# A change to a kernel

A Trainium2 kernel in Tile. Each change is traced through the code before it is run; then its result is given, and at the end why.

## The inputs

From the reference program:

~~~python
D_MODEL = 1024
BATCH = 1
SEQ = 512
DEPTH = 1
PLE_DIM = 256
CONV_WIDTH = 1024
CONV_K = 3
N_HEADS = 4
QK_DIM = 1024
V_DIM = 2048
DK = QK_DIM // N_HEADS
DV = V_DIM // N_HEADS
CHUNK = 64
EPS = 1e-6
SPLIT_SIZES = (CONV_WIDTH, CONV_WIDTH, CONV_WIDTH, CONV_WIDTH,
               QK_DIM, QK_DIM, V_DIM, V_DIM, V_DIM, N_HEADS, N_HEADS,
               D_MODEL, D_MODEL)
N_IN = sum(SPLIT_SIZES)
SPLIT_POINTS = tuple(int(s) for s in np.cumsum(SPLIT_SIZES)[:-1])
kernel_name = "hybrid_shortconv_mlstm_gated_merge"
_drawn_inputs = setup_inputs
def setup_inputs(seed: int = 0) -> dict:
    key = jax.random.key(seed)
    ks = jax.random.split(key, 16)
    nrm = jax.random.normal
    f32 = jnp.float32
    x = nrm(ks[0], (BATCH, SEQ, D_MODEL), f32)
    p = nrm(ks[1], (DEPTH, BATCH, SEQ, PLE_DIM), f32)
    g_mix = 1.0 + 0.02 * nrm(ks[2], (DEPTH, D_MODEL), f32)
    w_in = nrm(ks[3], (DEPTH, D_MODEL, N_IN), f32) * D_MODEL ** -0.5
    conv_w = nrm(ks[4], (DEPTH, CONV_K, CONV_WIDTH), f32) * CONV_K ** -0.5
    conv_b = 0.02 * nrm(ks[5], (DEPTH, CONV_WIDTH), f32)
    w_a_out = nrm(ks[6], (DEPTH, CONV_WIDTH, D_MODEL), f32) * CONV_WIDTH ** -0.5
    gb_noise = 0.1 * nrm(ks[7], (DEPTH, 2 * N_HEADS), f32)
    f_offset = jnp.concatenate([jnp.zeros((N_HEADS,), f32), jnp.linspace(3.0, 6.0, N_HEADS, dtype=f32)])
    b_gates = gb_noise + f_offset
    g_head = 1.0 + 0.02 * nrm(ks[8], (DEPTH, V_DIM), f32)
    w_b_out = nrm(ks[9], (DEPTH, V_DIM, D_MODEL), f32) * V_DIM ** -0.5
    w_o = nrm(ks[10], (DEPTH, D_MODEL, D_MODEL), f32) * D_MODEL ** -0.5
    g_ple = 1.0 + 0.02 * nrm(ks[11], (DEPTH, D_MODEL), f32)
    w_ple_gate = nrm(ks[12], (DEPTH, D_MODEL, D_MODEL), f32) * D_MODEL ** -0.5
    w_ple = nrm(ks[13], (DEPTH, PLE_DIM, D_MODEL), f32) * PLE_DIM ** -0.5
    g_final = 1.0 + 0.02 * nrm(ks[14], (D_MODEL,), f32)
    return {"x": x, "p": p, "g_mix": g_mix, "w_in": w_in, "conv_w": conv_w,
            "conv_b": conv_b, "w_a_out": w_a_out, "b_gates": b_gates,
            "g_head": g_head, "w_b_out": w_b_out, "w_o": w_o, "g_ple": g_ple,
            "w_ple_gate": w_ple_gate, "w_ple": w_ple, "g_final": g_final}
def setup_inputs(seed=0):
    import zlib
    import numpy as np
    out = dict(_drawn_inputs(seed))
    spreads = {}
    factors = {'g_mix': 4.185,
     'conv_b': 44.696,
     'g_head': 64.0,
     'g_ple': 64.0,
     'g_final': 8.251,
     'p': 8.0,
     'w_ple_gate': 8.0,
     'w_ple': 8.0}
    for name, (base, spread) in spreads.items():
        noise = np.random.default_rng([zlib.crc32(name.encode()), seed]).standard_normal(out[name].shape)
        drawn = base * np.exp(spread * noise) if base else spread * noise
        out[name] = __import__('jax').numpy.asarray(drawn.astype(out[name].dtype))
    for name, factor in factors.items():
        out[name] = (out[name] * factor).astype(out[name].dtype)
    return out
~~~

## The kernel

This version passes the check below. Parts that the changes do not touch are left out, as marked.

~~~python
from collections import deque
from contextlib import ExitStack
import concourse.bass as bass
import concourse.tile as tile
from concourse import mybir
from concourse.masks import make_identity
from concourse._compat import with_exitstack
F32 = mybir.dt.float32
F32R = mybir.dt.float32r
AF = mybir.ActivationFunctionType
ALU = mybir.AluOpType
P = 128
S = 512
NT = S // P
D = 1024
KT = D // P
PLE = 256
NH = 4
DK = 256
DV = 512
EPS = 1e-6
NEG = -1e30
XA, BA, CA, ZA = 0, 1024, 2048, 3072
Q, K, V, O, ZB = 4096, 5120, 6144, 8192, 10240
IG, GA, GB = 12288, 12296, 13320
HC = 4
HH = HC // 2
CW = 512
NRAW = 4
@with_exitstack
def hybrid_block(ctx, tc, x, p, g_mix, w_in, conv_w, conv_b, w_a_out, b_gates, g_head,
# ... lines 32 to 34 left out
    ET = mybir.EngineType
    ctx.enter_context(tc.manual_schedule(engines={ET.PE, ET.Activation, ET.DVE, ET.Pool}))
    const = ctx.enter_context(tc.tile_pool(name="const", bufs=1))
    wraw = ctx.enter_context(tc.tile_pool(name="wraw", bufs=NRAW))
    wsplit = ctx.enter_context(tc.tile_pool(name="wsplit", bufs=2))
    ps_mm = ctx.enter_context(tc.tile_pool(name="ps_mm", bufs=4, space=bass.MemoryType.PSUM))
    ps_x = ctx.enter_context(tc.tile_pool(name="ps_x", bufs=4, space=bass.MemoryType.PSUM))
    dram = ctx.enter_context(tc.tile_pool(name="dram", bufs=1, space=bass.MemoryType.DRAM))
    def open_pool(name, bufs=1, **kw):
        c = tc.tile_pool(name=name, bufs=bufs, reuse_waits="tile", **kw)
        return c, c.__enter__()
    def close(*cs):
        for c in cs:
            c.__exit__(None, None, None)
# ... lines 49 to 55 left out
    H2 = S // 2
    def chunk(view, k0, pieces):
        got, pos = [], 0
        for c, n in pieces:
            got.append((view[:, k0:k0 + HC, c:c + n], slice(0, HC), slice(pos, pos + n)))
            pos += n
        chunks.append(got)
        return len(chunks) - 1
    def block(view, pieces, halves=(0, HC)):
        for k0 in halves:
            operands.append((chunk(view, k0, pieces), []))
    def pair(view, p1, p2, on_dve=0):
        where = ((p1, 0), (p1, HC), (p2, HC), (p2, 0)) if on_dve == 2 else ((p1, 0), (p1, HC), (p2, 0), (p2, HC))
        b11, b21, b12, b22 = (chunk(view, k, p) for p, k in where)
        if on_dve == 2:
            b12, b22 = b22, b12
        e2, e3 = (dve if on_dve >= n else None for n in (2, 1))
        t3 = [(b12, b22, e3)]
        operands.extend([(b11, [(b11, b12, None)]), (b21, [] if e3 else t3), (b11, [(b11, b22, e2)]),
                         (b22, t3 if e3 else []), (b11, [(b11, b21, e2)]), (b12, []), (b11, [])])
# ... lines 76 to 108 left out
    for i, (r, add) in enumerate(operands):
        last_use[r] = i
        for to, c, eng in add:
# ... lines 112 to 115 left out
    raws, splits, pieces, active, fresh = {}, {}, deque(), [], []
    def load_raw(between=None):
        i = state["raw"]
        state["raw"] += 1
        raws[i] = spare[i] if i in spare else wraw.tile([P, HC, CW], F32, name=f"wraw{i}", tag="wraw")
        for src, ks, cs in chunks[i]:
            nc.sync.dma_start(raws[i][:, ks, cs], src)
            if between:
                between = between()
        if i in begun:
            active.append(begin_sum(i))
    def add_chunk(to, c, ks):
        for src, _, cs in chunks[c]:
            nc.gpsimd.dma_start(raws[to][:, ks, cs], src[:, ks, :], accum_op=ALU.add)
    def begin_sum(i):
        yield
        yield
        for h in range(2):
            add_chunk(i, begun[i], slice(HH * h, HH * h + HH))
    def load_free():
        while state["raw"] < len(chunks):
            i = state["raw"]
            if (spare[i] is None) if i in spare else (sum(c not in spare for c in raws) >= NRAW):
                break
            load_raw()
    def split_tiles(i, h):
        parts = [wsplit.tile([P, HH, CW], F32R, name=f"w{u}{i}{h}", tag=f"w{u}{h}", align_bytes=256)
                 for u in ("hi", "lo")]
        splits.setdefault(i, []).append(parts)
        return raws[operands[i][0]][:, HH * h:HH * h + HH, :], *parts
    def split_half(i, h, e_lo=None):
        t, hi, lo = split_tiles(i, h)
        act.activation(hi, t, AF.Copy)
        (e_lo or dve).tensor_tensor(lo, t, hi.bitcast(F32), ALU.subtract)
        ks = slice(HH * h, HH * h + HH)
        for to, c, eng in operands[i][1]:
            if eng is not None:
                eng.tensor_tensor(raws[to][:, ks, :], raws[to][:, ks, :], raws[c][:, ks, :], ALU.add)
            else:
                add_chunk(to, c, ks)
        if h == 1:
            done(i)
    def done(i):
        for c in [c for c in raws if last_use[c] == i]:
            del raws[c]
        load_free()
    def queue_split():
        i = state["split"]
        if i < len(operands):
            state["split"] = i + 1
            pieces.extend((i, h) for h in range(2))
    def next_operand(follow=True):
        i = state["use"]
        state["use"] += 1
        while pieces:
            split_half(*pieces.popleft())
        if follow:
            queue_split()
        got = splits.pop(i)
        return [[got[kt // HH][u][:, kt % HH, :] for kt in range(HC)] for u in range(2)]
    def tick():
        new = [g for g in fresh if not next(g, True)]
        fresh.clear()
        if pieces:
            split_half(*pieces.popleft())
        active[:] = [g for g in active if not next(g, True)] + new
    def step(*some):
        tick()
        fresh.extend(g for g in some if g is not None)
    def drain():
        while active or fresh:
            tick()
    def mm3(ps, a, b, first, last, **kw):
        pe.matmul(ps, lhsT=a[0], rhs=b[0], start=first, stop=False, **kw)
        pe.matmul(ps, lhsT=a[0], rhs=b[1], start=False, stop=False, **kw)
        pe.matmul(ps, lhsT=a[1], rhs=b[0], start=False, stop=last, **kw)
    def cut(hi, lo, src, scale=None):
        if scale is None:
            act.activation(hi, src, AF.Copy)
            dve.tensor_tensor(lo, src, hi.bitcast(F32), ALU.subtract)
        else:
            act.activation(hi, src, AF.Copy, scale=scale)
            dve.scalar_tensor_tensor(lo, src, scale, hi.bitcast(F32), ALU.mult, ALU.subtract)
    def newton(e, a, r):
        dve.tensor_tensor(e, a, r, ALU.mult)
        dve.tensor_tensor(e, e, r, ALU.mult)
        dve.tensor_scalar(e, e, -0.5, 1.5, ALU.mult, ALU.add)
    ident = const.tile([P, P], F32, name="ident")
    make_identity(nc, ident)
    cmask = const.tile([P, P], F32, name="cmask")
# ... lines 206 to 208 left out
    mhalf = const.tile([P, NT], F32, name="mhalf")
    pool.memset(mhalf, -0.5)
    ones = const.tile([P, 1], F32, name="ones")
    dve.memset(ones, 1.0)
    nmr = const.tile([64, S], F32R, name="nmr", align_bytes=256)
    pool.memset(nmr.bitcast(F32), 0.0)
    sel = const.tile([64, NH, P], F32R, name="sel", align_bytes=256)
    pool.memset(sel.bitcast(F32), 0.0)
    ple_d = dram.tile([P, NT, D], F32, name="ple_d")
    yt_d = [dram.tile([P, 2, HC, H2], F32, name=f"yt_d{h}") for h in range(NH)]
    qk_d = {h: dram.tile([P, 4, S], F32, name=f"qk_d{h}") for h in (1, 3)}
    sg_d = [dram.tile([P, NT, CW], F32, name=f"sg_d{g}") for g in range(4)]
    z_d = {h: dram.tile([P, NT, DV], F32, name=f"z_d{h}") for h in (1, 3)}
    hn_ctx, hnp = open_pool("hn", side="right")
    hn_hi = hnp.tile([P, KT, S], F32R, name="hn_hi", align_bytes=256)
    hn_lo = hnp.tile([P, KT, S], F32R, name="hn_lo", align_bytes=256)
    hn = (hn_hi, hn_lo)
    hs_ctx, hsp = open_pool("hs", side="right")
    hs = {i: [hsp.tile([P, HC, H2], F32R, name=f"hs{i}{u}", align_bytes=256) for u in range(2)] for i in (1, 0, 3, 2)}
    tp_ctx, tp = open_pool("temps")
    def temp(tag, name=None, dt=F32):
        return tp.tile([P, S], dt, name=name or tag, tag=tag, bufs={"c": 3}.get(tag, 2))
    order = ["ma", "mb"]
    def bank(m, tag=None):
        return ps_mm.tile([P, S], F32, name="mm", tag=tag or order[m // 2], bufs=2)
    def block_fm(post=None):
        pss = [None] * 4
        for c in range(2):
            w = next_operand()
            for m in range(4):
                if c == 0:
                    pss[m] = bank(m)
                for kt in range(HC):
                    mm3(pss[m], [u[kt][:, m * P:(m + 1) * P] for u in w], [u[:, c * HC + kt, :] for u in hn],
                        c == 0 and kt == 0, c == 1 and kt == HC - 1)
                step(post(m, pss[m]) if c == 1 else None)
    def block_tm(lhs, post):
        pss = [None] * NT
        for c, (parts, k0) in enumerate(lhs):
            w = next_operand()
            for t in range(NT):
                if c == 0:
                    pss[t] = bank(t)
                for kt in range(HC):
                    mm3(pss[t], [u[:, k0 + kt, t * P:(t + 1) * P] for u in parts], [u[kt] for u in w],
                        c == 0 and kt == 0, c == len(lhs) - 1 and kt == HC - 1)
                step(post(t, pss[t]) if c == len(lhs) - 1 else None)
    def strassen(lhs, sink, fm=False, groups=1, place=None, at_once=False):
        acc, bb, cc, sn, sv = ([None, None] for _ in range(5))
        def product(j, banks, tag, task):
            for g in range(groups):
                w = next_operand()
                x = lhs[j * groups + g]
                for i in range(2):
# ... lines 263 to 273 left out
                    step(task(i) if g == groups - 1 else None)
        def snap(to, i, tag, src, scale):
            to[i] = temp(tag)
            act.activation(to[i], src, AF.Copy, scale=scale)
        def out(u, v, op, n, t):
            c = place(n, t) if place else temp("c")
            dve.tensor_tensor(c, u, v, op)
            return c
        def t1(i):
            snap(sn, i, "s", acc[i], 1.0)
            yield
        def t2(i):
            c = out(sn[i], bb[i], ALU.add, 0, i)
            yield
            yield from sink(0, i, c)
        def t3(i):
            snap(sv, i, "v", cc[i], 1.0)
            yield
        def t5(i):
            snap(sn, i, "s", acc[i], -1.0)
            c = out(sn[i], cc[i], ALU.subtract, 1, i)
            yield
            yield from sink(1, i, c)
        def t6(i):
            snap(sn, i, "s", acc[i], -1.0)
            c = out(sn[i], sv[i], ALU.subtract, 1, 2 + i)
            if not at_once:
                yield
            yield from sink(1, 2 + i, c)
# ... lines 303 to 311 left out
    def sink_conv(c, u, v, ya, ct):
# ... lines 313 to 316 left out
        def taps(f):
            to = v[:, part[f]]
            dve.tensor_scalar(to, u[:, f, 2:], w[f][2], None, ALU.mult)
            for j in range(2):
                dve.scalar_tensor_tensor(to, u[:, f, j:j + H2], w[f][j], to, ALU.mult, ALU.add)
        def put(src, h):
            if not ya:
                ya.extend(hp.tile([P, KT, S], F32R, name=f"ya{i}", tag=t, align_bytes=256) for i, t in enumerate(("qk", "vv")))
            to = [t[:, c:c + 2, h * H2:(h + 1) * H2] for t in ya]
            src = src.rearrange("p (f s) -> p f s", f=2)
            act.activation(to[0], src, AF.Copy)
            yield
            dve.tensor_tensor(to[1], src, to[0].bitcast(F32), ALU.subtract)
        def split(t):
            return t.rearrange("p (f s) -> p f s", f=2)
        def first(i, src):
            if i == 0:
                held["x"] = src
                return
            dve.memset(u[:, :, :2], 0.0)
            dve.tensor_tensor(u[:, :, 2:], split(held["x"]), split(src), ALU.mult)
            for f in range(2):
                yield
                taps(f)
        def second(i, src):
            if i == 0:
                for f in range(2):
                    dve.scalar_tensor_tensor(v[:, part[f]], v[:, part[f]], b[f], src[:, part[f]], ALU.add, ALU.mult)
                return
            z = temp("e", "cz")
            act.activation(z, src, AF.Sigmoid)
            dve.tensor_tensor(v, v, src, ALU.mult)
            yield
            dve.tensor_tensor(v, v, z, ALU.mult)
            yield
            yield from put(v, 0)
        def third(i, src):
            if i == 0:
                held["b"] = src
                return
            z = temp("e", "cz")
            act.activation(z, src, AF.Sigmoid)
            g = held["g"] = ct[0]
            dve.tensor_tensor(g, held["b"], src, ALU.mult)
            yield
            dve.tensor_tensor(g, g, z, ALU.mult)
        def fourth(i, src):
            if i == 0:
                held["x"] = ct[1]
                act.activation(held["x"], src, AF.Copy)
                yield
                return
            dve.tensor_copy(u[:, :, :2], u[:, :, H2:])
            dve.tensor_tensor(u[:, :, 2:], split(held["x"]), split(src), ALU.mult)
            g = held["g"]
# ... lines 372 to 377 left out
            yield
            yield from put(g, 1)
        def sink(n, t, src):
            yield from ((first, fourth), (second, third))[n][t // 2](t % 2, src)
        return sink
    start_ctx, sp = open_pool("start")
    pin = sp.tile([P, NT, PLE], F32, name="pin", tag="hsf0", align_bytes=256)
# ... lines 385 to 388 left out
    raws[0] = wraw.tile([P, HC, CW], F32, name="wraw0", tag="wraw")
    def load_ple(n):
        for src, ks, cs in chunks[0][2 * n:2 * n + 2]:
            nc.sync.dma_start(raws[0][:, ks, cs], src)
# ... lines 393 to 395 left out
    def keep_warm(n):
        for _ in range(n):
            pe.matmul(warm, lhsT=hn_lo[:, 0, :P], rhs=hn_lo[:, 0, :], start=True, stop=True)
    keep_warm(6)
    pT = [sp.tile([P, 2, S], F32R, name=f"pT{i}", tag="pT" if i else "hsf1", align_bytes=256) for i in range(2)]
    wg = sp.tile([P, KT, P], F32R, name="wg", align_bytes=256)
    prow = sp.tile([64, P], F32, name="prow")
    wg_raw = sp.tile([P, KT, 2 * NH], F32, name="wg_raw")
    bg = sp.tile([NH, 2], F32, name="bg")
    ss = sp.tile([P, NT], F32, name="ss")
    tmp = [sp.tile([P, NT], F32, name=f"rtmp{i}") for i in range(3)]
    ples = [temp(u, f"ple{i}") for i, u in enumerate("cccessvv")]
    xin = sp.tile([P, NT, D], F32, name="xin", tag="xin")
    hnf = sp.tile([P, KT, S], F32, name="hnf")
    sq = hnf[:, 0:2, :].rearrange("p k s -> p (k s)")
    x_v = x[0].rearrange("(t p) d -> p t d", p=P)
    for i in range(2):
# ... lines 413 to 416 left out
    load_raw()
    nc.gpsimd.dma_start(prow[0:8, :], g_mix[0].rearrange("(c p) -> c p", p=P))
    nc.gpsimd.dma_start(prow[8:32, :], conv_w[0].rearrange("j (c p) -> (j c) p", p=P))
    nc.gpsimd.dma_start(prow[32:40, :], conv_b[0].rearrange("(c p) -> c p", p=P))
    nc.gpsimd.dma_start(prow[40:56, :], g_head[0].rearrange("(c p) -> c p", p=P))
    nc.gpsimd.dma_start(prow[56:64, :], g_ple[0].rearrange("(c p) -> c p", p=P))
    nc.gpsimd.dma_start(wg_raw, w_in_v[:, :, IG:IG + 2 * NH])
    nc.gpsimd.dma_start(bg, b_gates[0].rearrange("(g h) -> h g", g=2))
    prm = const.tile([P, 64], F32, name="prm")
    gm = prm[:, 0:8]
# ... lines 427 to 431 left out
    def turn_p(k):
        pt = bank(k)
        for t in range(NT):
            pe.transpose(pt[:, t * P:(t + 1) * P], pin[:, t, k * P:(k + 1) * P], ident)
        return pt
    def square_x(t):
        act.activation(sq, xin[:, t, :], AF.Square, accum_out=ss[:, t:t + 1])
    def power_x(t):
        dve.tensor_scalar(tmp[0][:, t:t + 1], ss[:, t:t + 1], 1.0 / D, EPS, ALU.mult, ALU.add)
        pool.tensor_tensor(tmp[1][:, t:t + 1], tmp[0][:, t:t + 1], mhalf[:, :1], ALU.pow)
    def scale_x(t):
        a, r, e = (u[:, t:t + 1] for u in tmp)
        dve.scalar_tensor_tensor(e, r, a, r, ALU.mult, ALU.mult)
        dve.tensor_scalar(e, e, -0.5, 1.5, ALU.mult, ALU.add)
        dve.tensor_scalar(xin[:, t, :], xin[:, t, :], r, e, ALU.mult, ALU.mult)
    def turn_x(k):
        pt = ps_x.tile([P, S], F32, name="pt", tag="x")
        for t in range(NT):
            pe.transpose(pt[:, t * P:(t + 1) * P], xin[:, t, k * P:(k + 1) * P], ident)
        cut(hn_hi[:, k, :], hn_lo[:, k, :], pt, gm[:, k:k + 1])
    def join_x(k):
        dve.tensor_tensor(hnf[:, k:k + 2, :], hn_hi[:, k:k + 2, :].bitcast(F32), hn_lo[:, k:k + 2, :].bitcast(F32), ALU.add)
    def keep_ple(t, n, ps, on_dve=False):
        u = ples[4 * n + t]
        if on_dve:
            dve.tensor_copy(u, ps)
        else:
            act.activation(u, ps, AF.Copy)
    for h in range(2):
        split_tiles(0, h)
    def split_quarter(q, e_lo):
        hi, lo = (u[:, q % HH, :] for u in splits[0][q // HH])
        raw = raws[0][:, q, :]
        act.activation(hi, raw, AF.Copy)
        e_lo.tensor_tensor(lo, raw, hi.bitcast(F32), ALU.subtract)
    def quarter(q):
        hi, lo = (u[:, q % HH, :] for u in splits[0][q // HH])
        return hi, lo, raws[0][:, q, :]
    def low(hi, lo, src):
        dve.tensor_tensor(lo, src, hi.bitcast(F32), ALU.subtract)
    ptp = turn_p(0)
    dve.tensor_copy(pT[0][:, 0, :], ptp)
    hi, lo, raw = quarter(0)
    act.activation(hi, raw, AF.Copy)
    low(pT[0][:, 0, :], pT[1][:, 0, :], ptp)
    low(hi, lo, raw)
# ... lines 478 to 489 left out
    def ple_part(ps, n, k, t):
        mm3(ps, [u[:, k, t * P:(t + 1) * P] for u in pT], [whi[2 * n + k], wlo[2 * n + k]], k == 0, k == 1)
    pss = [ps_x.tile([P, S], F32, name="mmp", tag="x") for t in range(NT)]
    for i, (a, b) in enumerate(((pT[0], whi), (pT[1], whi), (pT[0], wlo))):
        for t in range(NT):
            pe.matmul(pss[t], lhsT=a[:, 0, t * P:(t + 1) * P], rhs=b[0], start=i == 0, stop=False)
    for t in range(NT):
        ple_part(pss[t], 0, 1, t)
    power_x(0)
    keep_ple(0, 0, pss[0], True)
    power_x(1)
    for hi, lo, raw in quarters:
        act.activation(hi, raw, AF.Copy)
        low(hi, lo, raw)
    keep_ple(1, 0, pss[1])
# ... lines 505 to 516 left out
    pt = ps_x.tile([P, S], F32, name="pt", tag="x")
# ... lines 518 to 530 left out
        src = wg_raw[:, :, g * NH:(g + 1) * NH]
# ... lines 532 to 536 left out
    for n in range(2):
        for t in range(NT):
            nc.sync.dma_start(ple_d[:, t, n * CW:(n + 1) * CW], ples[4 * n + t])
    load_free()
    pss = [bank(m) for m in range(4)]
# ... lines 542 to 544 left out
    for h in range(2):
        for m in range(4):
            for kt in range(HH):
                mm3(pss[m], [u[:, kt, m * P:(m + 1) * P] for u in w[h]], [u[:, h * HH + kt, :] for u in hn],
                    h == 0 and kt == 0, False)
            if h == 0:
                turn_x(HC + m)
# ... lines 552 to 555 left out
    def left():
        a11, a12 = (hnf[:, c * HC:(c + 1) * HC, :H2] for c in range(2))
        a21, a22 = (hnf[:, c * HC:(c + 1) * HC, H2:] for c in range(2))
        hsf = [sp.tile([P, HC, H2], F32, name=f"hsf{i}", tag=f"hsf{i}", align_bytes=256) for i in range(2)]
        yield
# ... lines 561 to 566 left out
        low = None
        for i, src, scale in ((0, hsf[0], 1.0), (3, a12, 1.0), (1, hsf[1], -1.0), (2, a21, 1.0)):
            act.activation(hs[i][0], src, AF.Copy, scale=scale)
            if low:
                dve.scalar_tensor_tensor(*low)
            low = (hs[i][1], src, scale, hs[i][0].bitcast(F32), ALU.mult, ALU.subtract)
            yield
        dve.scalar_tensor_tensor(*low)
    hq = [[u[:, c * HC:(c + 1) * HC, v * H2:(v + 1) * H2] for u in hn] for c, v in ((0, 0), (1, 0), (1, 1))]
    hn_lhs = [hq[0], hq[1], hs[0], hs[3], hs[1], hs[2], hq[2]]
    def keep_qk(m, ps, wait=None):
        u = temp("eevv"[m], "qk_s")
        act.activation(u, ps, AF.Copy)
        if wait is None:
            nc.gpsimd.dma_start(qk_d[1][:, m, :], u)
        else:
            wait.append(u)
        yield
    rows = sp.tile([NH, 8, S], F32, name="rows", tag="xin")
    li, lf, la, u1, off, bcf, ul0f, mxf = (rows[:, i, :] for i in range(8))
    bc, ul0, mx, lfv = (u.rearrange("h (t l) -> h t l", l=P) for u in (bcf, ul0f, mxf, lf))
    PAIR = {(j, t): t * (t + 1) // 2 + j for t in range(NT) for j in range(t + 1)}
    ul = rows[:, 2:5, :].rearrange("h a b -> h (a b)").rearrange("h (n s) -> h n s", s=P)
    mrow = lf
    carry = const.tile([NH, NT], F32, name="carry")
    def gate_rows():
# ... lines 593 to 598 left out
        act.activation(la, lf, AF.Abs)
        act.activation(la, la, AF.Exp, scale=-1.0)
        yield
        dve.tensor_scalar(u1, la, 1.0, None, ALU.add)
# ... lines 603 to 612 left out
        yield
        act.activation(ul[:, 0, :], ul0[:, 0, :], AF.Copy)
        for t in range(1, NT):
            n0, n1 = PAIR[(0, t - 1)], PAIR[(0, t)]
            act.activation(ul[:, n1:n1 + t, :], ul[:, n0:n0 + t, :], AF.Identity, bias=bc[:, t - 1, P - 1:P])
            act.activation(ul[:, n1 + t, :], ul0[:, t, :], AF.Copy)
        for t in range(NT):
            if t == 0:
# ... lines 621 to 625 left out
            if t % 2:
                yield
        act.activation(nmr[0:NH], mxf, AF.Copy, scale=-1.0)
        dve.scalar_tensor_tensor(mrow, mxf, -1.0, bcf, ALU.mult, ALU.subtract)
        yield
        ptc = ps_x.tile([P, S], F32, name="ptc", tag="x")
# ... lines 632 to 636 left out
        yield
        act.activation(colsb, ptc[:, :56], AF.Copy)
    colsb = const.tile([P, 56], F32, name="colsb")
    enm = const.tile([P, NT, NH], F32, name="enm")
    cols = const.tile([P, 8, NT], F32, name="cols")
    w = next_operand()
    psg = ps_x.tile([P, S], F32, name="psg", tag="x")
    for k in range(KT):
        pe.matmul(psg, lhsT=wg[:, k, :], rhs=hn_hi[:, k, :], start=k == 0, stop=False)
        pe.matmul(psg, lhsT=wg[:, k, :], rhs=hn_lo[:, k, :], start=False, stop=k == KT - 1)
    active.append(gate_rows())
    active.append(left())
    for m in range(4):
        for kt in range(HC):
            mm3(pss[m], [u[kt][:, m * P:(m + 1) * P] for u in w], [u[:, HC + kt, :] for u in hn],
                False, kt == HC - 1)
        step(keep_qk(m, pss[m]))
    def sink_gate(g):
        def sink(n, t, src):
            sg = temp("e", "sg") if n == 0 and t > 1 else src
            act.activation(sg, src, AF.Sigmoid)
            nc.scalar.dma_start(sg_d[g + n][:, t, :], sg)
            yield
        return sink
    qk_0 = []
    block_fm(lambda m, ps: keep_qk(m, ps, qk_0))
    drain()
    close(start_ctx)
    POFF = [0, 512, 896, 1152]
    T0 = [0, 128, 256, 384]
    def ptile(u, j, t):
        a = POFF[j] + (t - j) * P
        return u[:, a:a + P]
    def turn(h, y):
        yc = hp.tile([P, 2, 2, HC, H2], F32, name="yc", tag="vv", align_bytes=256)[:, 0]
        pts = {}
        for i in range(3):
            for v in range(2 * i - 2, 2 * i) if i else ():
                act.activation(yc[:, :, v, :], pts[v].rearrange("p (h s) -> p h s", h=2), AF.Copy,
                               scale=gh[:, 4 * h + v:4 * h + v + 1])
            for v in range(2 * i, 2 * i + 2) if i < 2 else ():
                pts[v] = ps_x.tile([P, S], F32, name="pty", tag="x")
                for t in range(NT):
                    pe.transpose(pts[v][:, t * P:(t + 1) * P], y[:, t, v * P:(v + 1) * P], ident)
            if i < 2:
                yield
        nc.gpsimd.dma_start(yt_d[h], yc)
    def qk_tile():
        both = hp.tile([P, 2, 4, S], F32R, name="qk", tag="qk", align_bytes=256)
        return [both[:, i] for i in range(2)]
    def recut(h, qk):
        for _ in range(7):
            yield
        raw = hp.tile([P, 2, 4, S], F32, name="qk_raw", tag="vv", align_bytes=256)[:, 0]
# ... lines 691 to 700 left out
    def scores(h, qk, pr, pp, done):
# ... lines 702 to 709 left out
        pnb = ps_x.tile([P, S], F32, name="pnb", tag="x")
        pe.matmul(pnb, lhsT=sel[:, h, :], rhs=nmr, start=True, stop=True)
        yield
        negb = hq2.tile([P, S], F32, name="negb")
        act.activation(negb, pnb, AF.Copy)
        negd = hq2.tile([P, NT, P], F32, name="negd")
        dve.tensor_tensor(negd, negb.rearrange("p (t l) -> p t l", l=P),
# ... lines 717 to 720 left out
        for k in range(NT + 3):
            if k < NT:
                t0 = min(T0[k], 256)
                sc[k] = ps_x.tile([P, S], F32, name="sc", tag="x")
                for d in range(2):
                    mm3(sc[k][:, t0:S], [u[:, 2 + d, k * P:(k + 1) * P] for u in qk],
                        [u[:, d, t0:S] for u in qk], d == 0, d == 1)
                e[k] = temp("e")
                for t in range(k, NT):
                    c = 4 * PAIR[(k, t)] + h
                    src = negd[:, t, :] if t == k else negb[:, t * P:(t + 1) * P]
                    act.activation(e[k][:, t * P:(t + 1) * P], src, AF.Exp, bias=colsb[:, c:c + 1])
            sl = {j: slice(POFF[j], POFF[j] + S - T0[j]) for j in range(k - 3, k) if 0 <= j < NT}
            if k - 2 in sl:
                act.activation(pr[0][:, sl[k - 2]], pp[:, sl[k - 2]], AF.Copy)
            if k - 3 in sl:
                dve.tensor_tensor(pr[1][:, sl[k - 3]], pp[:, sl[k - 3]], pr[0][:, sl[k - 3]].bitcast(F32), ALU.subtract)
            if k - 1 in sl:
                j = k - 1
                dve.scalar_tensor_tensor(pp[:, sl[j]], sc[j][:, T0[j]:], DK ** -0.5, e[j][:, T0[j]:], ALU.mult, ALU.mult)
            if k - 3 in sl and k - 3 > 0:
                pool.tensor_tensor(pp[:, T0[k - 3]:S], pp[:, T0[k - 3]:S], pp[:, sl[k - 3]], ALU.add)
            yield
            if k == NT:
                done()
    def head(h, qk):
        vv = []
        def sink_qk(n, t, src):
            fs, ps = slice(2 * (t % 2), 2 * (t % 2) + 2), slice(t // 2 * H2, (t // 2 + 1) * H2)
            src = src.rearrange("p (f s) -> p f s", f=2)
            if n == 1:
                nc.gpsimd.dma_start(qk_d[h + 1][:, fs, ps], src)
                return
            if not qk:
                qk.extend(qk_tile())
            cut(*[u[:, fs, ps] for u in qk], src)
            yield
        if h == 2:
            strassen(hn_lhs, sink_qk, True)
        pr = [hq2.tile([P, 1280], F32R, name=f"pr{i}", align_bytes=256) for i in range(2)]
        pp = hq2.tile([P, 1280], F32, name="pp")
        gt = []
        def sink_vo(n, t, src):
            if n == 0:
                if not vv:
                    both = hp.tile([P, 2, NT, DV], F32R, name="vv", tag="vv", align_bytes=256)
                    vv.extend(both[:, i] for i in range(2))
                act.activation(vv[0][:, t, :], src, AF.Copy)
                if t < 2:
                    yield
                dve.tensor_tensor(vv[1][:, t, :], src, vv[0][:, t, :].bitcast(F32), ALU.subtract)
            elif h % 2:
                so = temp("e", "so")
                act.activation(so, src, AF.Sigmoid)
                dve.tensor_tensor(gt[0][:, t, :], gt[0][:, t, :], so, ALU.mult)
# ... lines 776 to 778 left out
        def scored():
            both = hp.tile([P, 2, NT, DV], F32, name="gty", tag="qk", align_bytes=256)
            gt.extend(both[:, i] for i in range(2))
            if h % 2:
                nc.gpsimd.dma_start(gt[0], z_d[h])
        active.append(scores(h, qk, pr, pp, scored))
        strassen(hn_lhs, sink_vo)
        gt, y = gt
        den, dabs, inv, hss, hr, *htmp = (cols[:, i, :] for i in range(8))
        def denominators(psd):
            dve.tensor_copy(den, psd[:, :NT])
            dve.scalar_tensor_tensor(dabs, den, -1.0, den, ALU.mult, ALU.max)
            dve.tensor_tensor(dabs, dabs, enm[:, :, h], ALU.max)
            dve.reciprocal(inv, dabs)
            yield
        def weighted_sum(t, ps):
            dve.tensor_scalar(y[:, t, :], ps, inv[:, t:t + 1], None, ALU.mult)
            junk = temp("e", "junk")
            act.activation(junk, y[:, t, :], AF.Square, accum_out=hss[:, t:t + 1])
            yield
        late = []
        for t in range(NT):
            ps = ps_x.tile([P, S], F32, name="pv", tag="x")
            for j in range(t + 1):
                mm3(ps, [ptile(u, j, t) for u in pr], [u[:, j, :] for u in vv], j == 0, j == t)
            if t == 1:
                psd = ps_x.tile([P, S], F32, name="psd", tag="x")
                for i in range(NT):
                    pe.matmul(psd[:, i:i + 1], lhsT=pp[:, i * P:(i + 1) * P], rhs=ones, start=True, stop=True)
            late.append(weighted_sum(t, ps))
            if t == 0:
                step()
# ... lines 811 to 813 left out
        def norm(t):
            dve.scalar_tensor_tensor(y[:, t, :], y[:, t, :], hr[:, t:t + 1], gt[:, t, :], ALU.mult, ALU.mult)
        def rsqrt():
            a, r, e = htmp
            dve.tensor_scalar(a, hss, 1.0 / DV, EPS, ALU.mult, ALU.add)
            pool.tensor_tensor(r, a, mhalf, ALU.pow)
            yield
            newton(e, a, r)
            dve.tensor_tensor(hr, r, e, ALU.mult)
            for t in range(NT) if h % 2 else ():
                norm(t)
                if t == 1:
                    yield
        def sink_z(n, t, src):
            sz = temp("e", "sz")
            act.activation(sz, src, AF.Sigmoid)
            if n == 1:
                dve.tensor_tensor(src, sz, src, ALU.mult)
                nc.gpsimd.dma_start(z_d[h + 1][:, t, :], src)
                yield
                return
            dve.tensor_tensor(sz, sz, src, ALU.mult)
            dve.tensor_tensor(gt[:, t, :], gt[:, t, :], sz, ALU.mult)
            yield
            norm(t)
            yield
        active.append(rsqrt())
        if h % 2 == 0:
            strassen(hn_lhs, sink_z)
        return y
    def finish(h, y, wait):
        for _ in range(wait):
            yield
        yield from turn(h, y)
    hp_ctx, hp = open_pool("heads")
    hq_ctx, hq2 = open_pool("scores")
    qks = [qk_tile()] + [[] for _ in range(3)]
    for h in range(NH):
        y = head(h, qks[h])
        active.append(finish(h, y, 2 + h % 2))
        if h % 2 == 0:
            active.append(recut(h + 1, qks[h + 1]))
            strassen(hn_lhs, sink_gate(h))
    close(hq_ctx)
    ya = []
    mp_ctx, mp = open_pool("merge")
    m = mp.tile([P, NT, D], F32, name="m", tag="m")
    cv_ctx, cvp = open_pool("conv")
    cu = cvp.tile([P, 2, H2 + 2], F32, name="cu")
    cv = cvp.tile([P, S], F32, name="cv")
    ct = [m[:, 2 + i, CW:] for i in range(2)]
    for c in range(0, KT, 2):
        strassen(hn_lhs, sink_conv(c, cu, cv, ya, ct), True)
    close(hs_ctx, hn_ctx)
    yf_ctx, yfp = open_pool("yf", side="right")
    wb_ctx, wbp = open_pool("wb", side="right")
    yf = {h: (wbp if h == 3 else yfp).tile([P, 2, HC, H2], F32, name=f"yf{h}", tag=f"yf{h}", align_bytes=256) for h in (0, 2, 1, 3)}
    for h in (0, 2, 1, 3):
        nc.gpsimd.dma_start(yf[h], yt_d[h])
    hsf = wbp.tile([P, 2, HC, H2], F32, name="yhs", tag="yhs", align_bytes=256)
    hsf = [hsf[:, g] for g in range(2)]
    units = {}
    def left_high(k):
        j, g = divmod(k, 2)
        a11, a21, a12, a22 = (yf[2 * g + r][:, v] for r, v in ((0, 0), (0, 1), (1, 0), (1, 1)))
        src = (a11, a12, hsf[g], a12, a11, a21, a22)[j]
        both = wbp.tile([P, 2, HC, H2], F32R, name=f"l{k}", tag=f"ring{k % 3}", align_bytes=256)
        units[k] = [both[:, u] for u in range(2)]
        scale = -1.0 if j == 4 else 1.0
        act.activation(units[k][0], src, AF.Copy, scale=scale)
        return lambda: dve.scalar_tensor_tensor(both[:, 1], src, scale, both[:, 0].bitcast(F32), ALU.mult, ALU.subtract)
    def left_first():
        for _ in range(5):
# ... lines 887 to 903 left out
    def left_heads():
        yield
        for k in range(3, 14):
# ... lines 907 to 909 left out
            low()
            made.append(k)
            if k == 5:
                spare[place_b12] = wbp.tile([P, HC, CW], F32, name="wraws", tag="yhs", align_bytes=256)
# ... lines 914 to 919 left out
    def load_gate(to):
        if todo:
            n, t = todo.popleft()
            nc.gpsimd.dma_start(to, sg_d[n][:, t, :])
            sgb.append(to)
    def gate_conv(n):
        sga = [temp(u, "sga") for u in "sscc"]
        for t in range(NT):
            nc.sync.dma_start(sga[t], sg_d[2 + n][:, t, :])
        def post(t, ps):
            dve.tensor_tensor(m[:, t, n * CW:(n + 1) * CW], sga[t], ps, ALU.mult)
            yield
        return post
    active.append(left_first())
    block_tm([(ya, 0), (ya, HC)], gate_conv(0))
    close(cv_ctx)
    sg_ctx, sgp = open_pool("gates")
    for i in range(4):
        load_gate(temp("e", "sgb") if i > 1 else sgp.tile([P, S], F32, name=f"sgx{i}"))
    block_tm([(ya, 0), (ya, HC)], gate_conv(1))
    la, lb = (hp.tile([P, 2, 2, HC, H2], F32R, name=f"l{u}", tag=t, align_bytes=256) for u, t in (("a", "qk"), ("b", "vv")))
    o_a11, o_s1, o_s2, o_a12 = ([u[:, i, v] for v in range(2)] for u in (la, lb) for i in range(2))
    o_a22 = []
    f21, f1 = (yf[0][:, v] for v in range(2))
    f22 = yf[1][:, 0]
    f11 = []
    def quarter_turned(h, n):
        pts = [ps_x.tile([P, S], F32, name="pth", tag="x") for _ in range(2)]
        for i in range(HC):
            for t in range(2):
                k = n * HC + i
                pe.transpose(pts[i // 2][:, (i % 2) * H2 + t * P:(i % 2) * H2 + (t + 1) * P],
                             m[:, 2 * h + t, k * P:(k + 1) * P], ident)
        return [(slice(2 * i, 2 * i + 2), pts[i].rearrange("p (f s) -> p f s", f=2)) for i in range(2)]
    def cut_quarter(to, q):
        for ks, pt in q:
            cut(*[u[:, ks, :] for u in to], pt)
    made = []
    def keep_quarter(to, q):
        for ks, pt in q:
            act.activation(to[:, ks, :], pt, AF.Copy)
    def lefts_1():
        assert len(made) == 14 or max(made) >= 11
        q = quarter_turned(0, 1)
        yield
        keep_quarter(f21, q)
        q = quarter_turned(0, 0)
        yield
        keep_quarter(f22, q)
        dve.tensor_tensor(f1, f22, f21, ALU.subtract)
        yield
        cut(*o_s1, f1)
    def lefts_2():
        q = quarter_turned(1, 1)
        yield
        cut_quarter(o_a11, q)
        for ks, pt in q:
            f11.append((ks, temp("c", "f11")))
            act.activation(f11[-1][1].rearrange("p (f s) -> p f s", f=2), pt, AF.Copy)
    def lefts_3():
        for ks, f in f11:
            dve.tensor_tensor(f1[:, ks, :], f1[:, ks, :], f.rearrange("p (f s) -> p f s", f=2), ALU.add)
        act.activation(o_s2[0], f1, AF.Copy, scale=-1.0)
        yield
        q = quarter_turned(1, 0)
        yield
        cut_quarter(o_a12, q)
        yield
        dve.scalar_tensor_tensor(o_s2[1], f1, -1.0, o_s2[0].bitcast(F32), ALU.mult, ALU.subtract)
        for ks, pt in q:
            dve.tensor_tensor(f1[:, ks, :], f1[:, ks, :], pt, ALU.subtract)
        yield
        act.activation(o_s4[0], f1, AF.Copy)
        yield
        dve.tensor_tensor(o_s4[1], f1, o_s4[0].bitcast(F32), ALU.subtract)
        for ks, f in f11:
            dve.tensor_tensor(f21[:, ks, :], f.rearrange("p (f s) -> p f s", f=2), f21[:, ks, :], ALU.subtract)
        act.activation(o_s3[0], f21, AF.Copy)
        yield
        dve.tensor_tensor(o_s3[1], f21, o_s3[0].bitcast(F32), ALU.subtract)
        u = yfp.tile([P, 2, HC, H2], F32R, name="lc", tag="yf2", align_bytes=256)
        o_a22.extend(u[:, v] for v in range(2))
        act.activation(o_a22[0], f22, AF.Copy)
        yield
        dve.tensor_tensor(o_a22[1], f22, o_a22[0].bitcast(F32), ALU.subtract)
    def sink_heads(n, t, src):
        sg = sgb.popleft()
        mc = m[:, t, n * CW:(n + 1) * CW]
        dve.tensor_tensor(sg, sg, src, ALU.mult)
        dve.tensor_tensor(mc, mc, sg, ALU.add)
        yield
        if n == 1 and t % 2:
            active.append((lefts_1, lefts_2)[t // 2]())
        yield
        load_gate(sg)
    active.append(left_heads())
    strassen(units, sink_heads, groups=2, at_once=True)
    close(wb_ctx, sg_ctx)
    ep_ctx, ep = open_pool("end")
    wo_ctx, wop = open_pool("wo", side="right")
    ls = wop.tile([P, 2, 2, HC, H2], F32R, name="ls", align_bytes=256)
    o_s4, o_s3 = ([ls[:, i, v] for v in range(2)] for i in range(2))
    xr = ep.tile([P, NT, D], F32, name="xr")
    xs = [xr[:, (t + 2) % NT, :] for t in range(NT)]
    gfin = ep.tile([P, D], F32, name="gfin")
    ess = ep.tile([P, NT, 2], F32, name="ess")
    etot = ep.tile([P, NT], F32, name="etot")
    er = ep.tile([P, NT], F32, name="er")
    etmp = [ep.tile([P, NT], F32, name=f"etmp{i}") for i in range(3)]
    half = [slice(0, CW), slice(CW, D)]
    ple = {}
    def load_x(h, n):
        for t in range(2 * h, 2 * h + 2):
            nc.gpsimd.dma_start(xs[t][:, half[n]], x[0, t * P:(t + 1) * P, half[n]])
    def load_ends():
        u = mp.tile([P, NT, D], F32, name="ple", tag="m")
        for t in (2, 3, 0, 1):
            nc.sync.dma_start(u[:, t, :], ple_d[:, t, :])
            ple[t] = u[:, t, :]
        nc.sync.dma_start(gfin, g_final.partition_broadcast(P))
    h2 = {}
    def turn_to(h, n):
        if h not in h2:
            u = hp.tile([P, 2, KT, H2], F32R, name="h2", tag=("vv", "qk")[h], align_bytes=256)
            h2[h] = [u[:, v] for v in range(2)]
        pts = [ps_x.tile([P, S], F32, name="ptk", tag="x") for _ in range(2)]
        at = [pts[i % 2][:, i // 2 * H2:(i // 2 + 1) * H2] for i in range(HC)]
        for i in range(HC):
            for t in range(2):
                k = n * HC + i
                pe.transpose(at[i][:, t * P:(t + 1) * P], xs[2 * h + t][:, k * P:(k + 1) * P], ident)
        yield
        for i in range(HC):
            k = n * HC + i
            cut(h2[h][0][:, k, :], h2[h][1][:, k, :], at[i], gp[:, k:k + 1])
    load_x(1, 1)
    load_x(0, 0)
    active.append(lefts_3())
    acc, bb, cc = ([None, None] for _ in range(3))
    def residual(row, n, op, src, first, last):
        def post(i):
            t = 2 * (2 - row) + i
            sl = xs[t][:, half[n]]
            if first:
                act.activation(sl, src[i], AF.Copy, scale=-1.0 if op == ALU.subtract else 1.0)
                yield
                nc.gpsimd.dma_start(sl, x[0, t * P:(t + 1) * P, half[n]], accum_op=ALU.add)
                return
            dve.tensor_tensor(sl, sl, src[i], op)
            if last:
                sq = temp("c", "esq")
                act.activation(sq, sl, AF.Square, accum_out=ess[:, t, n:n + 1])
            yield
            if last and i == 1:
                yield from turn_to(2 - row, n)
        return post
    for left, banks, tag, row, n, op, first, last in (
            (o_a11, acc, order[0], 1, 0, ALU.add, True, False),
            (o_s1, cc, order[1], 2, 1, ALU.subtract, True, False),
            (o_a12, bb, "x", 1, 0, ALU.add, False, True),
            (o_s2, acc, None, 1, 1, ALU.subtract, False, False),
            (o_s4, cc, None, 1, 1, ALU.subtract, False, True),
            (o_s3, acc, None, 2, 1, ALU.subtract, False, True),
            (o_a22, acc, None, 2, 0, ALU.add, False, True)):
        w = next_operand()
        post = residual(row, n, op, banks, first, last)
        for i in range(2):
            if tag:
                banks[i] = ps_x.tile([P, S], F32, name="mmb", tag="x") if tag == "x" else bank(i, tag)
            for kt in range(HC):
                mm3(banks[i], [u[:, kt, i * P:(i + 1) * P] for u in left], [u[kt] for u in w],
                    bool(tag) and kt == 0, kt == HC - 1, skip_group_check=not tag)
            step(post(i))
    load_ends()
    def norm_scale():
        yield
        a, r, e = etmp
        dve.tensor_tensor(etot, ess[:, :, 0], ess[:, :, 1], ALU.add)
        dve.tensor_scalar(a, etot, 1.0 / D, EPS, ALU.mult, ALU.add)
        pool.tensor_tensor(r, a, mhalf, ALU.pow)
        yield
        newton(e, a, r)
        dve.tensor_tensor(er, r, e, ALU.mult)
    active.append(norm_scale())
    fss = ep.tile([P, NT, 4], F32, name="fss")
    xg = ep.tile([P, NT, CW], F32, name="xg")
    def gated(ps, t, c):
        sl = xs[t][:, c]
        g = temp("e")[:, :c.stop - c.start]
        act.activation(g, ps, AF.Sigmoid, scale=er[:, t:t + 1])
        dve.tensor_tensor(g, g, ple[t][:, c], ALU.mult)
        dve.tensor_tensor(sl, sl, g, ALU.add)
    def squares(t, c, i):
        act.activation(temp("c")[:, :c.stop - c.start], xs[t][:, c], AF.Square, accum_out=fss[:, t, i:i + 1])
    def gate_embedding(t, ps):
        gated(ps, t, half[0])
        yield
        squares(t, half[0], 0)
        pool.tensor_tensor(xg[:, t, :], xs[t][:, half[0]], gfin[:, half[0]], ALU.mult)
    def lhs_x(t, k):
        return [u[:, k, t % 2 * P:(t % 2 + 1) * P] for u in h2[t // 2]]
    pss = [None] * NT
    w = {}
    for c, ts in ((0, (2, 3)), (1, (2, 3)), (1, (0, 1)), (0, (0, 1))):
        if c not in w:
            w[c] = next_operand(len(w) == 0)
        begin = pss[ts[0]] is None
        for t in ts:
            if begin:
                pss[t] = bank(t)
            for kt in range(HC):
                mm3(pss[t], lhs_x(t, c * HC + kt), [u[kt] for u in w[c]], begin and kt == 0, not begin and kt == HC - 1)
            if (c, t) == (1, 1):
                queue_split()
            step(None if begin else gate_embedding(t, pss[t]))
    base = ep.tile([P, NT], F32, name="base")
    wl = []
    def last_part(t, cs, a, b, ps):
        for c in cs:
            if c == len(wl):
                wl.append(next_operand())
            for kt in range(HC):
                mm3(ps[:, :b - a], lhs_x(t, c * HC + kt), [u[kt][:, a:b] for u in wl[c]], c == 0 and kt == 0, c == 1 and kt == HC - 1)
            tick()
    fs = ep.tile([P, NT], F32, name="fs")
    def power(t, i):
        a, r, _ = (u[:, t:t + 1] for u in etmp)
        dve.tensor_scalar(a, fss[:, t, i:i + 1], 1.0 / D, base[:, t:t + 1], ALU.mult, ALU.add)
        pool.tensor_tensor(r, a, mhalf[:, :1], ALU.pow)
    def final_scale(t):
        a, r, e = (u[:, t:t + 1] for u in etmp)
        dve.scalar_tensor_tensor(e, r, a, r, ALU.mult, ALU.mult)
        dve.tensor_scalar(e, e, -0.5, 1.5, ALU.mult, ALU.add)
        dve.tensor_tensor(fs[:, t:t + 1], r, e, ALU.mult)
    def final(t, n, on_act=False):
        y = temp("sv"[n], "y")
        f = fs[:, t:t + 1]
        if n:
            dve.scalar_tensor_tensor(y, xs[t][:, half[1]], f, gfin[:, half[1]], ALU.mult, ALU.mult)
        elif on_act:
            act.activation(y, xg[:, t, :], AF.Copy, scale=f)
        else:
            dve.tensor_scalar(y, xg[:, t, :], f, None, ALU.mult)
        (nc.scalar if on_act else nc.sync).dma_start(out[0, t * P:(t + 1) * P, half[n]], y)
    pss = [bank(t) for t in range(NT)]
    for t in range(2):
        last_part(t, [0], 0, CW, pss[t])
    drain()
    for t in range(3):
        last_part(t, [1] if t < 2 else [0, 1], 0, CW, pss[t])
    psl = ps_x.tile([P, S], F32, name="mml", tag="x")
    last_part(3, [0, 1], 0, CW // 2, pss[3])
    last_part(3, [0, 1], CW // 2, CW, psl)
    dve.tensor_scalar(base, fss[:, :, 0], 1.0 / D, EPS, ALU.mult, ALU.add)
    q = [slice(CW, CW + CW // 2), slice(CW + CW // 2, D)]
    gated(pss[0], 0, half[1])
    squares(0, half[1], 1)
    power(0, 1)
    gated(pss[1], 1, half[1])
    squares(1, half[1], 1)
    power(1, 1)
    final_scale(0)
# ... lines 1182 to 1184 left out
    for n in range(2):
        final(1, n)
    gated(pss[2], 2, half[1])
    squares(2, half[1], 1)
    power(2, 1)
    gated(pss[3][:, :CW // 2], 3, q[0])
    squares(3, q[0], 1)
    final_scale(2)
    final(2, 1)
    gated(psl[:, :CW // 2], 3, q[1])
    final(2, 0, True)
    squares(3, q[1], 2)
    dve.tensor_scalar(base[:, 3:4], fss[:, 3, 1:2], 1.0 / D, base[:, 3:4], ALU.mult, ALU.add)
    power(3, 2)
    final_scale(3)
    final(3, 0, True)
    final(3, 1)
    close(ep_ctx, mp_ctx, hp_ctx, tp_ctx, wo_ctx, yf_ctx)
_INS = ["x", "p", "g_mix", "w_in", "conv_w", "conv_b", "w_a_out", "b_gates", "g_head",
        "w_b_out", "w_o", "g_ple", "w_ple_gate", "w_ple", "g_final"]
def kernel(**inputs):
    import numpy as np
    import concourse.bacc as bacc
    from concourse.bass_utils import run_bass_kernel_spmd as run
    nc = bacc.Bacc("TRN2", target_bir_lowering=False, num_devices=1)
    arrays, args = {}, []
    for name in _INS:
        a = np.ascontiguousarray(inputs[name])
        arrays[f"in_{name}"] = a
        args.append(nc.dram_tensor(f"in_{name}", a.shape, mybir.dt.from_np(a.dtype), kind="ExternalInput").ap())
    args.append(nc.dram_tensor("out_0", (1, S, D), F32, kind="ExternalOutput").ap())
    with tile.TileContext(nc) as tc:
        hybrid_block(tc, *args)
    r = run(nc, [arrays], core_ids=[0])
    return r.results[0]["out_0"]
~~~

## The check

Each version is built for the chip and then run in the instruction-level simulator with its race detector on. The run must end, and the outputs must be finite and agree with the reference within bounds. A version can fail by a data race, a semaphore race, a deadlock, NaN or inf, wrong values, a read of memory that it has not written, or a refusal by the build. The simulator fills memory that was never written with NaN and refuses most reads of bytes that still belong to an earlier tile. Tile gives a tile its slot at its first write; tiles of one tag take their slots in the order in which the code first writes them, while other ready work may be reordered; a deadlock over slots is found when the kernel is built.

## Change 1, to the kernel above

~~~diff
--- before.py
+++ after.py
@@ -1017,7 +1017,7 @@
     close(wb_ctx, sg_ctx)
     ep_ctx, ep = open_pool("end")
     wo_ctx, wop = open_pool("wo", side="right")
-    ls = wop.tile([P, 2, 2, HC, H2], F32R, name="ls", align_bytes=256)
+    ls = wop.tile([P, 2, 2, HC, H2], F32R, name="ls", tag="ls", align_bytes=256)
     o_s4, o_s3 = ([ls[:, i, v] for v in range(2)] for i in range(2))
     xr = ep.tile([P, NT, D], F32, name="xr")
     xs = [xr[:, (t + 2) % NT, :] for t in range(NT)]
@@ -1028,11 +1028,13 @@
     etmp = [ep.tile([P, NT], F32, name=f"etmp{i}") for i in range(3)]
     half = [slice(0, CW), slice(CW, D)]
     ple = {}
-    def load_x(h, n):
-        for t in range(2 * h, 2 * h + 2):
-            nc.gpsimd.dma_start(xs[t][:, half[n]], x[0, t * P:(t + 1) * P, half[n]])
+    def load_x():
+        for n, h in ((0, 1), (1, 0), (1, 1), (0, 0)):
+            for t in range(2 * h, 2 * h + 2):
+                nc.gpsimd.dma_start(xs[t][:, half[n]], x[0, t * P:(t + 1) * P, half[n]])
+            yield
     def load_ends():
-        u = mp.tile([P, NT, D], F32, name="ple", tag="m")
+        u = wop.tile([P, NT, D], F32, name="ple", tag="ls", align_bytes=256)
         for t in (2, 3, 0, 1):
             nc.sync.dma_start(u[:, t, :], ple_d[:, t, :])
             ple[t] = u[:, t, :]
@@ -1052,37 +1054,40 @@
         for i in range(HC):
             k = n * HC + i
             cut(h2[h][0][:, k, :], h2[h][1][:, k, :], at[i], gp[:, k:k + 1])
-    load_x(1, 1)
-    load_x(0, 0)
+    ends = load_x()
+    next(ends)
+    active.append(ends)
     active.append(lefts_3())
     acc, bb, cc = ([None, None] for _ in range(3))
-    def residual(row, n, op, src, first, last):
+    def residual(row, n, op, src, last):
         def post(i):
             t = 2 * (2 - row) + i
             sl = xs[t][:, half[n]]
-            if first:
-                act.activation(sl, src[i], AF.Copy, scale=-1.0 if op == ALU.subtract else 1.0)
+            dve.tensor_tensor(sl, sl, src[i], op)
+            at_once = (row, n) == (2, 0)
+            if at_once:
+                square(t, n)
+            yield
+            if last:
+                turned = turn_to(2 - row, n) if i else iter(())
+                next(turned, None)
+                if not at_once:
+                    square(t, n)
                 yield
-                nc.gpsimd.dma_start(sl, x[0, t * P:(t + 1) * P, half[n]], accum_op=ALU.add)
-                return
-            dve.tensor_tensor(sl, sl, src[i], op)
-            if last:
-                sq = temp("c", "esq")
-                act.activation(sq, sl, AF.Square, accum_out=ess[:, t, n:n + 1])
-            yield
-            if last and i == 1:
-                yield from turn_to(2 - row, n)
+                yield from turned
         return post
-    for left, banks, tag, row, n, op, first, last in (
-            (o_a11, acc, order[0], 1, 0, ALU.add, True, False),
-            (o_s1, cc, order[1], 2, 1, ALU.subtract, True, False),
-            (o_a12, bb, "x", 1, 0, ALU.add, False, True),
-            (o_s2, acc, None, 1, 1, ALU.subtract, False, False),
-            (o_s4, cc, None, 1, 1, ALU.subtract, False, True),
-            (o_s3, acc, None, 2, 1, ALU.subtract, False, True),
-            (o_a22, acc, None, 2, 0, ALU.add, False, True)):
+    def square(t, n):
+        act.activation(temp("c", "esq"), xs[t][:, half[n]], AF.Square, accum_out=ess[:, t, n:n + 1])
+    for left, banks, tag, row, n, op, last in (
+            (o_a11, acc, order[0], 1, 0, ALU.add, False),
+            (o_s1, cc, order[1], 2, 1, ALU.subtract, False),
+            (o_a12, bb, "x", 1, 0, ALU.add, True),
+            (o_s2, acc, None, 1, 1, ALU.subtract, False),
+            (o_s4, cc, None, 1, 1, ALU.subtract, True),
+            (o_s3, acc, None, 2, 1, ALU.subtract, True),
+            (o_a22, acc, None, 2, 0, ALU.add, True)):
         w = next_operand()
-        post = residual(row, n, op, banks, first, last)
+        post = residual(row, n, op, banks, last)
         for i in range(2):
             if tag:
                 banks[i] = ps_x.tile([P, S], F32, name="mmb", tag="x") if tag == "x" else bank(i, tag)
@@ -1102,7 +1107,7 @@
         dve.tensor_tensor(er, r, e, ALU.mult)
     active.append(norm_scale())
     fss = ep.tile([P, NT, 4], F32, name="fss")
-    xg = ep.tile([P, NT, CW], F32, name="xg")
+    xg = mp.tile([P, NT, D], F32, name="xg", tag="m")[:, :, half[0]]
     def gated(ps, t, c):
         sl = xs[t][:, c]
         g = temp("e")[:, :c.stop - c.start]
~~~

### Trace

1. The diff, hunk by hunk.
 - `ls` in `wop` gains `tag="ls"`; the pool has one buffer.
 - `load_x` becomes a generator giving four pairs of x loads on the Pool queue, in (n, h) order (0,1), (1,0), (1,1), (0,0).
 - `ple` moves from `mp` tag "m" to `wop` tag "ls".
 - One load pair is issued by `next(ends)`; the rest hang on `active`, ahead of `lefts_3`.
 - `residual` loses `first`, the scaled Copy and the accumulating DMA. Every product now does `sl = sl op src[i]` on DVE.
 - The square moves into `square`, after the transposes except for (2,0).
 - `xg` moves from `ep` to the first half of a `[P, NT, D]` tile in `mp` tag "m".

2. Tag "ls". `ls` takes 2·2·4·256·4 = 16,384 bytes per partition and `ple` 4·1024·4 = 16,384, so the slot does not grow. Both ask for 256-byte alignment. Mixed F32R and F32 under one tag already occurs under "vv", where `yc` is F32 and `vv` F32R. Does `ple` overwrite live operands? The last readers of `ls` are the matmuls of `o_s4` (product 5) and `o_s3` (product 6). `load_ends()` stands after product 7, so the first DMA into `ple` waits for the release of `ls`, whose accessors are all earlier in the program. No access to `o_s3` or `o_s4` follows. PE does not need `ple` to reach product 6, so the wait has no cycle.

3. Tag "m". `xg` is 16,384 bytes like `m`. Its first write is `pool.tensor_tensor(xg[:, t, :], ...)` in `gate_embedding`. The last readers of `m` are the transposes of `quarter_turned(1, 0)` in `lefts_3`, an early step of the seven-product loop. Order in the tag is `m`, then `xg`, since `ple` has left it. Only columns 0 to 511 of `xg` are written, and `final` reads `xg[:, t, :]` on that same slice. All three Pool operands lie in SBUF, so GpSimd may run it. `ep` shrinks by 8 KiB; no pool grows.

4. Is every x quarter loaded before DVE reads it? Number the ticks from product 1, i = 0. `tick` runs `fresh` first, then a split piece, then `active`.
 - Before tick 1: `next(ends)` loads xs[2], xs[3], half 0.
 - Tick 1: xs[0], xs[1], half 1. Tick 2: xs[2], xs[3], half 1. Tick 3: xs[0], xs[1], half 0. Tick 4: the generator ends; `next(g, True)` gives True and it is dropped.
 - Product 1 (row 1, n 0) has t = 2 + i. Its posts run at ticks 2 and 3, after their load.
 - Product 2 (row 2, n 1) has t = i. Its posts run at ticks 4 and 5; the load was at tick 1.
 - Product 4 (row 1, n 1) first touches half 1 of xs[2] at tick 8; the load was at tick 2.
 - Product 7 (row 2, n 0) first touches half 0 of xs[0] at tick 14; the load was at tick 3.
 A DMA's data is ready only at its full semaphore count; Tile makes the DVE instruction wait on that, since the write is traced before the read.

5. Arithmetic. Before, product 1 wrote +acc and added x; now it is x + acc. Product 2 wrote −cc and added x; now it is x − cc. The other five operators are unchanged. The tensor operation takes one SBUF and one PSUM input and writes fp32 SBUF; the Trainium skill's PSUM page allows VectorE at most one PSUM tensor input, so it is legal.

6. Accumulation into `acc`. Product 4 adds onto `acc[i]` with no start flag. Product 1's DVE read of `acc[0]` is traced at tick 2, product 4's matmul before tick 7, so write-after-read is tracked. Products 6 and 7 likewise follow the reads of the preceding `acc` values: product 4's post(1) runs at tick 9, product 6's matmuls precede tick 11; product 6's post(0) runs at tick 12, product 7's first matmuls precede tick 13. The moved reader changes only the engine, from ScalarE to DVE.

7. Can DVE now stall for ever on an x load? DVE waits at tick 2 for the Pool queue's DMA. `xr` gets its slot at `next(ends)`, the same program point at which it was first written before. It may overlie `sgx0` and `sgx1`. There are four `sgb` buffers for eight gate tiles, returned in use order, so the printed rotation uses `sgx0` and `sgx1` for the first, second, fifth and sixth sinks; the last two use "e" temps. The end of `strassen` is partly left out, but a last sink still in `fresh` would run at tick 1, before the tick-2 post. Accumulating chunk DMAs ahead on Pool depend on loads and splits earlier in the program. Each dependence points backwards, so no ring of waits appears.

8. The rewritten post. For i = 0, `iter(())` makes `next(turned, None)` harmless. For i = 1 in product 3: tick 7 does the DVE update, tick 8 makes the transposes and the square, tick 9 resumes `turned` for the cuts. Before, the update and square were at tick 7, transposes at 8, cuts at 9, so the PE positions are the same. The transposes read both xs[2] and xs[3]; xs[2] was updated at tick 6. `square` is bound before the loop calls any post.

9. Slots for the transposed halves. `h2[1]` takes "qk" from `la` (`o_a11`, `o_s1`, products 1 and 2) in product 3's cuts at tick 9. `h2[0]` takes "vv" from `lb` (`o_s2`, `o_a12`, products 4 and 3) after product 6. Tag "x" has four slots: the `lefts_3` pair is last read at tick 4, product 3's turn writes at tick 8; `bb` is last read at tick 7, product 5's turn at tick 12; product 3's pair is cut at tick 9, product 6's turn comes at 14; product 5's pair is cut at 13, product 7's turn at 16. No slot is asked for before its reader is issued.

10. Tag "c", three buffers. Two `f11` tiles live until `lefts_3`'s tick 6 at `f21[:, ks, :]`. The first `esq` is now written at tick 7 and the second at tick 8, a tick later than before. Both come after the last `f11` read, so ScalarE does not wait for a later DVE instruction.

11. Does `norm_scale` read all of `ess`? Product 6's squares for t = 0 and 1 run at ticks 13 and 14. Product 7's `at_once` squares run at ticks 14 and 15. `norm_scale` reaches only its opening yield at tick 15 and reads `ess` at tick 16. Row 1's squares are earlier (product 5's at ticks 11 and 12). Every one of the eight cells is written first, and each square reads the final residual: `gated` changes xs only after its block's second pass. Had product 7's square been deferred too, the t = 1 cell would fall at tick 16, in `active` after `norm_scale`; the `at_once` branch avoids exactly that.

12. Weighing. No fault was met. The riskiest new access is DVE's in-place read of freshly loaded x at tick 2, closed by `next(ends)` before the loop and the matching load order; next is the square against `norm_scale`, closed by `at_once = (row, n) == (2, 0)`. What remains is the left-out tail of `strassen`, which the change does not alter. The version is expected to pass.

Verdict before the run: it passes the check (chance of passing: 90 in 100).

### Result

The version passed the check. It also gave the right result on a Trainium2 chip.

## Why change 1 passed

A near version read memory that it had not written, or went out of bounds:

~~~text
RuntimeError: Attempt to read data for sbuf tensor er_7128 (id: 940) accessed memory that's potentially conflicting with
  - wraws_6678 (line 913, id: 870)
~~~

From that version to this one:

~~~diff
--- before.py
+++ after.py
@@ -1065,12 +1065,18 @@
             sl = xs[t][:, half[n]]
             dve.tensor_tensor(sl, sl, src[i], op)
+            at_once = (row, n) == (2, 0)
+            if at_once:
+                square(t, n)
             yield
             if last:
                 turned = turn_to(2 - row, n) if i else iter(())
                 next(turned, None)
-                act.activation(temp("c", "esq"), sl, AF.Square, accum_out=ess[:, t, n:n + 1])
+                if not at_once:
+                    square(t, n)
                 yield
                 yield from turned
         return post
+    def square(t, n):
+        act.activation(temp("c", "esq"), xs[t][:, half[n]], AF.Square, accum_out=ess[:, t, n:n + 1])
     for left, banks, tag, row, n, op, last in (
             (o_a11, acc, order[0], 1, 0, ALU.add, False),
@@ -1092,5 +1098,4 @@
     load_ends()
     def norm_scale():
-        yield
         yield
         a, r, e = etmp
~~~

The narrow place is the handover from `ess` through `norm_scale` to `er`. `tick` runs `fresh` before `active`. With product 1's first step as tick 1, product 7's steps are ticks 13 and 14, and `norm_scale` joins `active` after them.

In this version it yields at tick 15, reads `ess` at 16 and writes `er` at 17. The embedding loop steps `None` at 15 and 16. `gate_embedding(2, ...)` enters `fresh` at 17, and `gated` reads `er` at 18. Product 7's last square is at 15, because of `at_once = (row, n) == (2, 0)`; deferred, it would come at 16, after `norm_scale`.

The near version deferred it and gave `norm_scale` a second opening `yield`. That made `ess` safe at 17 but moved the write of `er` to 18. There `fresh` goes first, so `scale=er[:, t:t+1]` was issued before any write of `er`. The message fits: a read of `er_7128` found bytes of `wraws_6678`. The message does not print the reading instruction, but `gated` is the only reader of `er` in the printed code, and its first call is at tick 18.

The rule comes from the code and the message: for most reads, as for this read of `er`, a tile must be written earlier in program order than its first read. Tile's semaphores cannot supply a write that is traced later than the read.

The trace in hindsight. Step 11 decided the `ess` half: recounted, product 7's squares are at 14 and 15 and the read is at 16. The other half was not traced: `er` is written at 17 and first read by `gated` at 18, one tick apart and with none to spare, since `fresh` runs first. Step 12 therefore ranked the x loads above the tighter place. Step 7 rested partly on what is not printed: the contents of `todo`, the tail of `strassen`, and where `xr` is placed. The pass settles that doubt for this build only; the chip also gave the right result.

To carry over. When work moves between yields of hand-scheduled generators, count ticks for both ends of each chain, the last write before the read and the result before its first reader, noting that `fresh` runs before `active`.
